# Gated convolution and gated linear recurrence block with gated embedding projection

A Trainium2 kernel in Tile, and a series of changes to it. Each change is traced through the code, then its result is given.

The kernel walks a flat list of weight chunks; each fp32 chunk is split into a rounded part and a remainder, and three matmuls per operand pair accumulate into PSUM banks. When a group of chunks ends, a generator epilogue is added to `active`, and `advance()` resumes every active generator once per position of the main loop, so elementwise work, transposes through DRAM and the recurrence in `hgrn` run beside the matmuls. `hgrn` forms its score matrix `a` level by level over halved blocks, copying masked PSUM products into SBUF. Three pool phases share the space, and the last section normalises and stores each half of the tokens. Tiles of one tag share a fixed number of slots, and the framework orders overlapping accesses and slot reuse with semaphores it generates itself.

## The inputs

The reference program's inputs, by name, type and shape:

~~~text
x: float32 [1, 256, 2048]
p: float32 [1, 1, 256, 256]
norm_mix_g: float32 [1, 2048]
w_in: float32 [1, 2048, 12288]
conv_w: float32 [1, 3, 1024]
lb_param: float32 [1, 1024]
hg_norm_g: float32 [1, 1024]
w_a_out: float32 [1, 1024, 2048]
w_b_out: float32 [1, 1024, 2048]
w_o: float32 [1, 2048, 2048]
ple_norm_g: float32 [1, 2048]
w_ple_gate: float32 [1, 2048, 2048]
w_ple_proj: float32 [1, 256, 2048]
final_norm_g: float32 [2048]
~~~

## The kernel

This version passes the check below.

~~~python
from contextlib import ExitStack
import numpy as np
import concourse.bass as bass
import concourse.tile as tile
from concourse import mybir
from concourse._compat import with_exitstack
F32 = mybir.dt.float32
F32R = mybir.dt.float32r
AF = mybir.ActivationFunctionType
ALU = mybir.AluOpType
PSUM = bass.MemoryType.PSUM
P = 128
T = 256
NT = T // P
D = 2048
KT = D // P
DC = 1024
DR = 1024
NH = 8
CW = 512
PLE = 256
EPS = 1e-6
WARM = 6
LB_FLOOR = 1e-30
LB_MAX = 1.0 - 1e-6
SCAN = 64
LEVELS = [128, 64, 32, 16, 8, 4]
_FIELD = {"c": 0, "b": 2, "xa": 4, "za": 6, "q": 8, "f": 10, "iv": 12, "og": 14, "ga": 16, "gb": 20}
IN_ORDER = [(n, j) for j in range(2) for n in ("f", "q", "iv", "og", "c", "xa", "za", "b")]
IN_ORDER += [(n, j) for j in range(4) for n in ("ga", "gb")]
PRM_GMIX, PRM_GPLE, PRM_GHG, PRM_LB, PRM_CONV = 0, 16, 32, 40, 48
PRM_N = 72
PAD_CONST, PAD_SMALL = 8, 64
@with_exitstack
def hybrid_kernel(ctx, tc, xT, x, pT, prm, gfin, masks, w_in, w_a, w_b, w_o, w_pg, w_pp, out):
    nc = tc.nc
    const = ctx.enter_context(tc.tile_pool(name="const", bufs=1))
    wp = ctx.enter_context(tc.tile_pool(name="wp", bufs=1))
    small = ctx.enter_context(tc.tile_pool(name="small", bufs=1))
    ps = ctx.enter_context(tc.tile_pool(name="ps", bufs=1, space=PSUM))
    big = ctx.enter_context(tc.tile_pool(name="big", bufs=1))
    dram = ctx.enter_context(tc.tile_pool(name="dram", bufs=1, space=bass.MemoryType.DRAM))
    pools, closers = {}, {}
    def open_pool(name, side):
        closers[name] = ExitStack()
        pools[name] = closers[name].enter_context(
            tc.tile_pool(name=name, bufs=1, side=side, reuse_waits="tile")
        )
    def close_pool(name):
        closers.pop(name).close()
        del pools[name]
    open_pool("branch", "right")
    open_pool("tmp1", "right")
    state = {"tmp": "tmp1"}
    uid = [0]
    def nm(s):
        uid[0] += 1
        return f"{s}_{uid[0]}"
    def t4(tag="t4", bufs=None):
        bufs = bufs or {"tmp1": 8, "tmp2": 5, "tmp3": 5}[state["tmp"]]
        return pools[state["tmp"]].tile([P, 1024], F32, tag=tag, bufs=bufs, name=nm(tag))
    def bank(tag):
        return ps.tile([P, CW], F32, tag=tag, bufs=4, name=nm(tag))
    def sc(n, tag="sc", bufs=12):
        return small.tile([P, n], F32, tag=tag, bufs=bufs, name=nm(tag))
    stream = []
    loaded = {}
    parts = {}
    def load(pos):
        w, g, c = stream[pos]
        if pos // 2 not in loaded:
            raw = wp.tile([P, 2, 2 * CW], F32, tag="raw", bufs=3, name=nm("raw"))
            loaded[pos // 2] = raw
            if FIRST <= pos < FIRST + 4:
                for i in range(2):
                    nc.sync.dma_start(out=raw[:, i, :], in_=w[g, :, c + i, :])
            elif pos >= FIRST:
                nc.sync.dma_start(out=raw, in_=w[g, :, c : c + 2, :])
        return loaded[pos // 2]
    def load_first(pos, queues):
        w, g, c = stream[pos]
        n = 2 * CW // len(queues)
        for i, eng in enumerate(queues):
            eng.dma_start(out=load(pos)[:, pos % 2, i * n : (i + 1) * n], in_=w[g, :, c, i * n : (i + 1) * n])
    def split(pos, halves=(0, 1)):
        w, g, c = stream[pos]
        src = load(pos)[:, pos % 2, :]
        pool, n = (pools["late"], 6) if (pos - state.get("late", len(steps))) % 10 < 6 and "late" in state else (wp, 4)
        if pos not in parts:
            parts[pos] = tuple(
                pool.tile([P, 2 * CW], F32R, tag=tag, bufs=n, name=nm(tag)) for tag in ("whi", "wlo")
            )
        hi, lo = parts[pos]
        s = slice(halves[0] * CW, (halves[-1] + 1) * CW)
        a = nc.scalar.activation(out=hi[:, s], in_=src[:, s], func=AF.Copy)
        v = nc.vector.tensor_tensor(
            out=lo[:, s], in0=src[:, s], in1=hi[:, s].bitcast(F32), op=ALU.subtract
        )
        state["splits"] = (a.ins, v.ins)
    groups = []
    groups += [("PP", j, w_pp, j, "pT") for j in range(4)]
    for n, (kind, j) in enumerate(IN_ORDER):
        groups.append((kind, j, w_in, n, "hT"))
        if kind == "gb":
            groups.append(("A", j, w_a, j, "yaT"))
            groups.append(("B", j, w_b, j, "ybT"))
    groups += [("O", j, w_o, j, "mT") for j in range(4)]
    groups += [("PG", j, w_pg, j, "x1T") for j in range(4)]
    steps = []
    active, done = [], 0
    for gi, (kind, j, w, g, op) in enumerate(groups):
        for c in range(w.shape[2]):
            stream.append((w, g, c))
            steps.append((gi, c))
    last_group = len(steps) - w_pg.shape[2]
    LEAD, AHEAD = 3, 4
    TOKENS, NORM = 10, 13
    FIRST = 6
    praw = t4()[:, : 2 * T]
    w0 = load(0)
    for k in range(2):
        s = slice(k * CW, (k + 1) * CW)
        nc.sync.dma_start(out=praw[:, k * T : (k + 1) * T], in_=pT[:, k, :])
        for eng, part in ((nc.scalar, slice(0, 64)), (nc.sync, slice(64, P))):
            eng.dma_start(out=w0[part, 0, s], in_=w_pp[0, part, 0, s])
    load_first(1, (nc.sync,))
    prm_t = const.tile([P, PRM_N], F32, name="prm_t")
    nc.sync.dma_start(out=prm_t, in_=prm)
    if PAD_CONST:
        nc.gpsimd.memset(const.tile([P, PAD_CONST], F32, name="pad"), 0.0)
    if PAD_SMALL:
        nc.gpsimd.memset(small.tile([P, PAD_SMALL], F32, name="pad_small"), 0.0)
    mhalf = const.tile([P, 8], F32, name="mhalf")
    nc.gpsimd.memset(mhalf, -0.5)
    nc.scalar.activation(out=sc(8, "table", 1), in_=mhalf, func=AF.Exp)
    carry = const.tile([P, 1024], F32, name="carry")
    nc.gpsimd.memset(carry, 1.0)
    nc.gpsimd.memset(carry.rearrange("p (n c) -> p n c", c=SCAN)[:, :, 0:1], 0.0)
    mask_t = const.tile([P, len(LEVELS) + 4, P], mybir.dt.int32, name="mask_t")
    def gain(base, k):
        return prm_t[:, base + k : base + k + 1]
    def operand(pool, tag, n):
        return tuple(pool.tile([P, n, T], F32R, tag=tag + x, bufs=1, name=nm(tag + x)) for x in "hl")
    class Joined:
        def __init__(self):
            self.of = []
        def __getitem__(self, at):
            p, k, t = at
            return self.of[k // 4][p, k % 4, t]
    def put(op, k, src, scale=None):
        hi, lo = op[0][:, k, :], op[1][:, k, :]
        if scale is None:
            nc.scalar.activation(out=hi, in_=src, func=AF.Copy)
            nc.vector.tensor_tensor(out=lo, in0=src, in1=hi.bitcast(F32), op=ALU.subtract)
        else:
            nc.scalar.activation(out=hi, in_=src, func=AF.Identity, scale=scale)
            nc.vector.scalar_tensor_tensor(
                out=lo, in0=src, scalar=scale, in1=hi.bitcast(F32), op0=ALU.mult, op1=ALU.subtract
            )
    def rsqrt_of(ss, n, width, tag):
        v = sc(n, tag + "v", 2)
        nc.vector.tensor_scalar(
            out=v, in0=ss, scalar1=1.0 / width, scalar2=EPS, op0=ALU.mult, op1=ALU.add
        )
        r = sc(n, tag + "r", 2)
        nc.gpsimd.tensor_tensor(out=r, in0=v, in1=mhalf[:, :n], op=ALU.pow)
        return r
    def blocks(ap):
        return ap.rearrange("p (c b e) -> p c b e", b=4, e=32)
    def spread(ap, t):
        return ap.rearrange("p (b c t e) -> p t c b e", b=4, c=4, t=NT)[:, t]
    def turned(src, lag, dst=None):
        d = dram.tile([P, 4, T], F32, tag="turn", bufs=3, name=nm("turn"))
        to = d.rearrange("(b i) a x -> a i b x", b=4)
        for a in range(4):
            nc.sync.dma_start(out=to[a], in_=src[32 * a : 32 * a + 32, :].rearrange("i (b x) -> i b x", b=4))
        yield
        nc.sync.dma_start(out=src, in_=d.rearrange("p a x -> p (a x)"))
        for _ in range(lag):
            yield
        dst = t4() if dst is None else dst
        nc.vector.transpose(
            out=dst.rearrange("p (k a e) -> p a k e", a=4, e=32), in_=src.rearrange("p (a k e) -> p a k e", a=4, e=32)
        )
        return dst
    def scaled(psum, dst, turn=False):
        for t in range(NT):
            nc.scalar.activation(
                out=spread(dst, t) if turn else dst[:, t * CW : (t + 1) * CW],
                in_=blocks(psum[t]) if turn else psum[t], func=AF.Identity,
                scale=state["rstd1"][:, t : t + 1],
            )
    def sig(psum, dst):
        for t in range(NT):
            nc.scalar.activation(
                out=dst[:, t * CW : (t + 1) * CW], in_=psum[t], func=AF.Sigmoid,
                scale=state["rstd1"][:, t : t + 1],
            )
    def times(psum, other, dst):
        for t in range(NT):
            s = slice(t * CW, (t + 1) * CW)
            nc.vector.scalar_tensor_tensor(
                out=dst[:, s], in0=psum[t], scalar=state["rstd1_2"][:, t : t + 1], in1=other[:, s],
                op0=ALU.mult, op1=ALU.mult,
            )
    def plain_times(psum, other, dst):
        for t in range(NT):
            nc.vector.tensor_tensor(
                out=spread(dst, t), in0=blocks(psum[t]), in1=blocks(other[:, t * CW : (t + 1) * CW]), op=ALU.mult
            )
    def segments(ap):
        return ap.rearrange("p (h k s c) -> p h k s c", h=4, k=2, c=SCAN)
    def ep_f(j, psum):
        fl = t4()
        scaled(psum, fl, True)
        sn = yield from turned(fl, 4)
        sg = t4()
        nc.scalar.activation(out=sg, in_=sn, func=AF.Sigmoid)
        yield
        nc.scalar.activation(out=sn, in_=sn, func=AF.Sigmoid, scale=-1.0)
        kT = t4("kT", 1)
        one, low = (state[n][:, j * 4 : j * 4 + 4] for n in ("oml", "lbm"))
        for h in range(4):
            s = slice(h * T, (h + 1) * T)
            nc.vector.tensor_scalar(
                out=sg[:, s], in0=sg[:, s], scalar1=one[:, h : h + 1], scalar2=low[:, h : h + 1],
                op0=ALU.mult, op1=ALU.add,
            )
        yield
        for h in range(4):
            s = slice(h * T, (h + 1) * T)
            nc.vector.tensor_scalar(
                out=kT[:, s], in0=sn[:, s], scalar1=one[:, h : h + 1], scalar2=None, op0=ALU.mult
            )
        yield
        yield
        lf, last = t4(), sc(8, "lfl", 2)
        lv, fv = segments(lf), segments(sg)
        nc.gpsimd.memset(lv[:, :, 1, :, 0:1], 0.0)
        nc.scalar.activation(out=lv[:, :, 0], in_=fv[:, :, 0], func=AF.Ln)
        nc.scalar.activation(
            out=lv[:, :, 1, :, 1:], in_=fv[:, :, 1, :, : SCAN - 1], func=AF.Ln
        )
        nc.scalar.activation(
            out=last.rearrange("p (h s) -> p h s", h=4), in_=fv[:, :, 1, :, SCAN - 1], func=AF.Ln
        )
        yield
        yield
        b, tot = t4("b", 1), sc(16, "tot", 2)
        nc.vector.tensor_tensor_scan(
            out=b, data0=carry, data1=lf, initial=0.0, op0=ALU.mult, op1=ALU.add
        )
        yield
        bv, tv = segments(b), tot.rearrange("p (h k s) -> p h k s", h=4, k=2)
        nc.vector.tensor_copy(out=tv[:, :, 0], in_=bv[:, :, 0, :, SCAN - 1])
        nc.vector.tensor_tensor(
            out=tv[:, :, 1], in0=bv[:, :, 1, :, SCAN - 1],
            in1=last.rearrange("p (h s) -> p h s", h=4), op=ALU.add,
        )
        state["kT", j], state["b", j], state["tot", j] = kT, b, tot
    def ep_q(j, psum):
        sg, qt = t4(), t4()
        sig(psum, sg)
        plain_times(psum, sg, qt)
        state["qT", j] = yield from turned(qt, 5, t4("qT", 1))
    def ep_iv(j, psum):
        v = t4("v", 1)
        scaled(psum, v)
        state["v", j] = v
        yield
    def ep_og(j, psum):
        sg, o = t4(), t4("og", 1)
        sig(psum, sg)
        times(psum, sg, o)
        state["og", j] = o
        yield
        yield from hgrn(j)
    def hgrn(j):
        kT, qT, b, tot, v, og = (state[n, j] for n in ("kT", "qT", "b", "tot", "v", "og"))
        tmp = pools["tmp1"]
        made = [0]
        def new_X():
            n, made[0] = made[0], made[0] + 1
            X = t4("X", 2) if n % 4 < 2 else pools["branch"].tile(
                [P, 1024], F32, tag=f"ybT{'hl'[n % 2]}{j}", bufs=1, name=nm("X")
            )
            return X.rearrange("p (w h t) -> p w h t", w=2, h=4)
        a = tmp.tile([P, 2, 4, P], F32, tag="a", bufs=1, name=nm("a"))
        nc.gpsimd.memset(a, 0.0)
        both = tmp.tile([P, 4, P], F32, tag="both", bufs=1, name=nm("both"))
        nc.gpsimd.memset(both, 0.0)
        aoff = tmp.tile([P, 4, P], F32, tag="aoff", bufs=1, name=nm("aoff"))
        def heads(ap):
            return ap.rearrange("p (h t) -> p h t", h=4)
        def quarters(B):
            for r in range(0, P, 32):
                c = {128: (r // 64 ^ 1) * 64, 64: r ^ 32}.get(B, r)
                n = max(B // 2, 32)
                yield slice(r, r + 32), slice(c, c + n)
        def products(bk, key, query, B, at=None):
            for h in range(4):
                for r, c in quarters(B):
                    nc.tensor.matmul(
                        heads(bk)[r, h, c if at is None else slice(at, at + 32)], key(h)[:, r], query(h)[:, c],
                        start=True, stop=True, tile_position=(0, r.start),
                    )
        def keep(dst, mask, src, at=None):
            if at is None:
                nc.vector.copy_predicated(
                    out=dst, data=src, mask=mask_t[:, mask : mask + 1, :].to_broadcast([P, 4, P])
                )
                return
            n = P // 32
            nc.vector.copy_predicated(
                out=dst.rearrange("p h (n c) -> p h n c", n=n),
                data=src[:, :, at : at + 32].rearrange("p h (n c) -> p h n c", n=1).to_broadcast([P, 4, n, 32]),
                mask=mask_t[:, mask : mask + 1, :].rearrange("p h (n c) -> p h n c", n=n).to_broadcast([P, 4, n, 32]),
            )
        def halves(ap, B):
            r = ap.rearrange("p (n two h) -> p n two h", two=2, h=B // 2)
            return r[:, :, 0, :], r[:, :, 1, :]
        def tiles(ap, B):
            return ap.rearrange("p (h k n two c) -> p h k n two c", h=4, k=2, two=2, c=B // 2)
        def combine(e, B):
            X = new_X()
            ev, kv, qv = tiles(e, B), tiles(kT, B), tiles(qT, B)
            xv = X.rearrange("p w h (n two c) -> p w h n two c", two=2, c=B // 2)
            for w, blk, half, src, eng in (
                (0, 0, 0, kv, nc.vector), (0, 1, 1, kv, nc.gpsimd),
                (1, 1, 0, qv, nc.vector), (1, 0, 1, qv, nc.gpsimd),
            ):
                eng.tensor_tensor(
                    out=xv[:, w, :, :, half, :], in0=ev[:, :, blk, :, half, :], in1=src[:, :, blk, :, half, :],
                    op=ALU.mult,
                )
            return X
        def level(B):
            n, h = 1024 // B, B // 2
            e = t4()
            bl, br = halves(b, B)
            el, er = halves(e, B)
            if B > SCAN:
                nc.scalar.activation(out=el, in_=halves(y, B)[0], func=AF.Exp, scale=-1.0)
                nc.scalar.activation(out=er, in_=br, func=AF.Exp)
            else:
                ref = bl[:, :, h - 1 : h].to_broadcast([P, n, h])
                nc.vector.tensor_tensor(out=el, in0=bl, in1=ref, op=ALU.subtract)
                nc.gpsimd.tensor_tensor(out=er, in0=br, in1=ref, op=ALU.subtract)
                nc.scalar.activation(out=el, in_=el, func=AF.Exp, scale=-1.0)
                nc.scalar.activation(out=er, in_=er, func=AF.Exp)
            return combine(e, B)
        y = t4("y", 1)
        nc.vector.tensor_tensor(
            out=y.rearrange("p (n c) -> p n c", c=SCAN), in0=b.rearrange("p (n c) -> p n c", c=SCAN),
            in1=tot.rearrange("p (n o) -> p n o", o=1).to_broadcast([P, 16, SCAN]), op=ALU.subtract,
        )
        yield
        if j == 0:
            m = lambda i: mask_t[:, i, :]
            for out, a0, a1, op in ((0, 0, 1, ALU.max), (1, 0, 7, ALU.mult), (0, 0, 6, ALU.mult), (0, 0, 8, ALU.max)):
                nc.vector.tensor_tensor(out=m(out), in0=m(a0), in1=m(a1), op=op)
        Xs = []
        for i in range(2, len(LEVELS)):
            Xs.append(level(LEVELS[i]))
            yield
            yield
            if i % 2:
                yield
        bk = bank("s")
        for i, X in enumerate(Xs):
            products(bk, lambda h: X[:, 0, h, :], lambda h: X[:, 1, h, :], LEVELS[2 + i], 32 * i)
        Xs = [level(LEVELS[0])]
        yield
        yield
        for i in range(4):
            keep(both, 2 + i, heads(bk), 32 * i)
        Xs.append(level(LEVELS[1]))
        yield
        yield
        yield
        e = t4()
        el, er = halves(e, P)
        yl, yr = halves(y, P)
        nc.vector.tensor_tensor(
            out=el, in0=yl,
            in1=tot.rearrange("p (n s) -> p n s", s=2)[:, :, 1:2].to_broadcast([P, 8, SCAN]), op=ALU.subtract,
        )
        nc.scalar.activation(out=el, in_=el, func=AF.Exp, scale=-1.0)
        nc.scalar.activation(out=er, in_=yr, func=AF.Exp, scale=-1.0)
        X = new_X()
        ev, kv, qv = (z.rearrange("p (h k t) -> p h k t", h=4, k=2) for z in (e, kT, qT))
        nc.vector.tensor_tensor(out=X[:, 0], in0=ev[:, :, 0], in1=kv[:, :, 0], op=ALU.mult)
        nc.gpsimd.tensor_tensor(out=X[:, 1], in0=ev[:, :, 1], in1=qv[:, :, 1], op=ALU.mult)
        f, rf = (t4()[:, :512] for _ in range(2))
        bl, br = halves(b, 2)
        nc.vector.tensor_tensor(
            out=f.rearrange("p (n c) -> p n c", c=1), in0=br, in1=bl, op=ALU.subtract
        )
        nc.scalar.activation(out=f, in_=f, func=AF.Exp)
        nc.vector.reciprocal(out=rf[:, :256], in_=f[:, :256])
        yield
        nc.vector.reciprocal(out=rf[:, 256:], in_=f[:, 256:])
        yield
        k2, q2 = tiles(kT, 2), tiles(qT, 2)
        fv, rv = (z.rearrange("p (h k n) -> p h k n", h=4, k=2) for z in (f, rf))
        for blk in range(2):
            kk, qq = k2[:, :, blk, :, 1 - blk, 0], q2[:, :, blk, :, 1 - blk, 0]
            nc.vector.tensor_tensor(out=kk, in0=kk, in1=rv[:, :, blk], op=ALU.mult)
            nc.gpsimd.tensor_tensor(out=qq, in0=qq, in1=fv[:, :, blk], op=ALU.mult)
            nc.vector.copy_predicated(
                out=a[:, blk],
                mask=mask_t[:, len(LEVELS) + blk : len(LEVELS) + blk + 1, :].to_broadcast([P, 4, P]), data=both,
            )
        yield
        yield
        bo = bank("s")
        for h in range(4):
            for r in range(0, P, 32):
                nc.tensor.matmul(
                    heads(bo)[r : r + 32, h, :], X[:, 0, h, r : r + 32], X[:, 1, h, :], start=True, stop=True,
                    tile_position=(0, r),
                )
        bk = [bank("s") for _ in range(2)]
        for i, X in enumerate(Xs):
            products(bk[0], lambda h: X[:, 0, h, :], lambda h: X[:, 1, h, :], LEVELS[i])
        for blk in range(2):
            kk, qq = (z.rearrange("p (h k t) -> p h k t", h=4, k=2)[:, :, blk, :] for z in (kT, qT))
            products(bk[blk], lambda h: kk[:, h, :], lambda h: qq[:, h, :], 2, 0 if blk else None)
        yield
        yield
        nc.scalar.activation(out=aoff.rearrange("p h t -> p (h t)"), in_=bo, func=AF.Copy)
        keep(a[:, 0], 0, heads(bk[0]))
        keep(a[:, 1], 1, heads(bk[0]))
        keep(a[:, 1], len(LEVELS) + 3, heads(bk[1]), 0)
        yield
        yield
        o = [bank("s") for _ in range(2)]
        for h in range(4):
            hs = slice(h * P, (h + 1) * P)
            nc.tensor.matmul(o[0][:, hs], a[:, 0, h, :], v[:, h * P : (h + 1) * P], start=True, stop=True)
            nc.tensor.matmul(o[1][:, hs], aoff[:, h, :], v[:, h * P : (h + 1) * P], start=True, stop=False)
            nc.tensor.matmul(
                o[1][:, hs], a[:, 1, h, :], v[:, CW + h * P : CW + (h + 1) * P], start=False, stop=True
            )
        yield
        sq, yb = t4(), t4()
        ss = sc(8, "ssh", 2)
        for n in range(8):
            t, h = n // 4, n % 4
            if n == 4:
                yield
            nc.scalar.activation(
                out=sq[:, n * P : (n + 1) * P], in_=o[t][:, h * P : (h + 1) * P], func=AF.Square,
                scale=state["rstd1"][:, t : t + 1], accum_out=ss[:, n : n + 1],
            )
        for t in range(NT):
            s = slice(t * CW, (t + 1) * CW)
            nc.vector.tensor_tensor(out=yb[:, s], in0=og[:, s], in1=o[t], op=ALU.mult)
        yield
        rh = rsqrt_of(ss, 8, P, "rh")
        yield
        for n in range(8):
            t, h = n // 4, n % 4
            if n == 4:
                yield
            nc.scalar.activation(
                out=spread(sq, t)[:, h], in_=yb[:, n * P : (n + 1) * P].rearrange("p (b e) -> p b e", e=32),
                func=AF.Identity, scale=rh[:, n : n + 1],
            )
        yb = yield from turned(sq, 3)
        for x, part in zip("hl", state["ybT"]):
            part.of.append(
                pools["branch"].tile([P, 4, T], F32R, tag=f"ybT{x}{j}", bufs=1, name=nm("ybT" + x))
            )
        for i in range(4):
            k = j * 4 + i
            put(state["ybT"], k, yb[:, i * T : (i + 1) * T], gain(PRM_GHG, k))
            if i == 1:
                yield
    def ep_c(j, psum):
        c = t4()
        for t in range(NT):
            nc.scalar.activation(
                out=c[:, t * CW : (t + 1) * CW], in_=psum[t], func=AF.Identity,
                scale=state["rstd1_2"][:, t : t + 1],
            )
        state["c", j] = c
        yield
    def ep_xa(j, psum):
        cx = t4()
        plain_times(psum, state["c", j], cx)
        cxT = yield from turned(cx, 4)
        cv = t4("cv", 1)
        for h in range(2):
            for i in range(2):
                n = h * 2 + i
                k = j * 4 + n
                d, s = cv[:, n * T : (n + 1) * T], cxT[:, n * T : (n + 1) * T]
                def w(tap):
                    c = PRM_CONV + tap * 8 + k
                    return prm_t[:, c : c + 1]
                nc.scalar.activation(out=d, in_=s, func=AF.Identity, scale=w(2))
                for tap, to, fr, n_ in (
                    (1, 1, 0, P - 1), (1, P, P + 1, P - 1), (1, T - 1, P - 1, 1),
                    (0, 2, 0, P - 2), (0, P, P + 2, P - 2), (0, T - 2, P - 1, 1), (0, T - 1, P - 2, 1),
                ):
                    if (tap, to) == (0, 2):
                        yield
                        yield
                    nc.vector.scalar_tensor_tensor(
                        out=d[:, to : to + n_], in0=s[:, fr : fr + n_], scalar=w(tap), in1=d[:, to : to + n_],
                        op0=ALU.mult, op1=ALU.add,
                    )
                if n < 3:
                    yield
                    yield
        state["cv", j] = cv
    def ep_za(j, psum):
        sg, zs = t4(), t4()
        sig(psum, sg)
        times(psum, sg, zs)
        state["zs", j] = zs
        yield
    def ep_b(j, psum):
        bz = t4()
        plain_times(psum, state["zs", j], bz)
        ya = yield from turned(bz, 4)
        nc.vector.tensor_tensor(out=ya, in0=state["cv", j], in1=ya, op=ALU.mult)
        yield
        hi, lo = (x[:, j * 4 : (j + 1) * 4, :].rearrange("p k t -> p (k t)") for x in state["yaT"])
        nc.scalar.activation(out=hi, in_=ya, func=AF.Copy)
        nc.vector.tensor_tensor(out=lo, in0=ya, in1=hi.bitcast(F32), op=ALU.subtract)
    def ep_ga(j, psum):
        g = t4("ga", 2)
        sig(psum, g)
        state["ga", j] = g
        yield
    def ep_gb(j, psum):
        g = t4("gb", 2)
        sig(psum, g)
        state["gb", j] = g
        yield
    def ep_a(j, psum):
        g = state["ga", j]
        for t in range(NT):
            s = slice(t * CW, (t + 1) * CW)
            nc.vector.tensor_tensor(out=g[:, s], in0=g[:, s], in1=psum[t], op=ALU.mult)
        yield
    def ep_bb(j, psum):
        ga, gb = state["ga", j], state["gb", j]
        for t in range(NT):
            s = slice(t * CW, (t + 1) * CW)
            nc.vector.tensor_tensor(out=gb[:, s], in0=gb[:, s], in1=psum[t], op=ALU.mult)
        m = t4()
        for t in range(NT):
            s = slice(t * CW, (t + 1) * CW)
            (nc.vector if j == 3 else nc.gpsimd).tensor_tensor(
                out=spread(m, t), in0=blocks(ga[:, s]), in1=blocks(gb[:, s]), op=ALU.add
            )
        m = yield from turned(m, 3)
        k = j * 4
        hi, lo = (x[:, k : k + 4, :].rearrange("p k t -> p (k t)") for x in state["mT"])
        nc.scalar.activation(out=hi, in_=m, func=AF.Copy)
        nc.vector.tensor_tensor(out=lo, in0=m, in1=hi.bitcast(F32), op=ALU.subtract)
    def ep_o(j, psum):
        xs = state["x"]
        x1 = t4()
        for t in range(NT):
            d = xs[:, t, j * CW : (j + 1) * CW]
            nc.vector.tensor_tensor(out=d, in0=d, in1=psum[t], op=ALU.add)
            nc.scalar.activation(out=spread(x1, t), in_=blocks(d), func=AF.Copy)
        turn = turned(x1, 2)
        next(turn)
        yield
        junk = t4()
        next(turn)
        for t in range(NT):
            nc.scalar.activation(
                out=junk[:, t * CW : (t + 1) * CW], in_=xs[:, t, j * CW : (j + 1) * CW], func=AF.Square,
                accum_out=state["ss2"][:, t * 4 + j : t * 4 + j + 1],
            )
        yield
        x1 = yield from turn
        for c in range(4):
            put(state["x1T"], j * 4 + c, x1[:, c * T : (c + 1) * T], gain(PRM_GPLE, j * 4 + c))
        if j == 3:
            tot = sc(2, "tot2", 1)
            nc.vector.tensor_reduce(
                out=tot, in_=state["ss2"].rearrange("p (t j) -> p t j", t=NT),
                axis=mybir.AxisListType.X, op=ALU.add,
            )
            state["rstd2"] = rsqrt_of(tot, NT, D, "r2")
    def ep_pp(j, psum):
        pw, d = t4(), dram.tile([P, 1024], F32, tag="kept", bufs=4, name=nm("kept"))
        for t in range(NT):
            state["evicted"] = nc.scalar.activation(
                out=pw[:, t * CW : (t + 1) * CW], in_=psum[t], func=AF.Copy
            ).ins
        state["kept", j] = d
        for _ in range(6):
            yield
        nc.sync.dma_start(out=d, in_=pw)
    def ep_pg(j, psum):
        xs, pw, gt = state["x"], state["pw", j], t4()
        junk = t4()
        for t in range(NT):
            s = slice(t * CW, (t + 1) * CW)
            d = xs[:, t, j * CW : (j + 1) * CW]
            nc.scalar.activation(
                out=gt[:, s], in_=psum[t], func=AF.Sigmoid, scale=state["rstd2"][:, t : t + 1]
            )
            nc.vector.tensor_tensor(out=gt[:, s], in0=gt[:, s], in1=pw[:, s], op=ALU.mult)
            nc.vector.tensor_tensor(out=d, in0=d, in1=gt[:, s], op=ALU.add)
            nc.scalar.activation(
                out=junk[:, s], in_=d, func=AF.Square,
                scale=D**-0.5, accum_out=state["ss3"][:, t * 6 + j : t * 6 + j + 1],
            )
        yield
        for t in range(NT):
            d = xs[:, t, j * CW : (j + 1) * CW]
            nc.gpsimd.tensor_tensor(out=d, in0=d, in1=state["gfin"][:, j * CW : (j + 1) * CW], op=ALU.mult)
    def last_half(t, h, psum):
        xs, pw, ss, n = state["x"], state["pw", 3], state["ss3"], CW // 2
        gt = t4()[:, :n]
        d = xs[:, t, 3 * CW + h * n : 3 * CW + (h + 1) * n]
        nc.scalar.activation(out=gt, in_=psum, func=AF.Sigmoid, scale=state["rstd2"][:, t : t + 1])
        nc.vector.tensor_tensor(
            out=gt, in0=gt, in1=pw[:, t * CW + h * n : t * CW + (h + 1) * n], op=ALU.mult
        )
        nc.vector.tensor_tensor(out=d, in0=d, in1=gt, op=ALU.add)
        nc.vector.scalar_tensor_tensor(
            out=gt, in0=d, scalar=1.0 / D, in1=d, op0=ALU.mult, op1=ALU.mult,
            accum_out=ss[:, t * 6 + 3 + h : t * 6 + 4 + h],
        )
    def sums_so_far(t):
        tot = state["tot3", t] = sc(1, "tot3", 2)
        ss = state["ss3"]
        nc.vector.tensor_tensor(
            out=ss[:, t * 6 + 3 : t * 6 + 4], in0=ss[:, t * 6 + 3 : t * 6 + 4],
            in1=ss[:, t * 6 + 5 : t * 6 + 6], op=ALU.add,
        )
        nc.vector.tensor_reduce(
            out=tot, in_=ss[:, t * 6 : t * 6 + 4], axis=mybir.AxisListType.X, op=ALU.add
        )
    def last_norm(t):
        xs, r, tot = state["x"], sc(1, "r3", 2), state["tot3", t]
        nc.vector.tensor_tensor(out=tot, in0=tot, in1=state["ss3"][:, t * 6 + 4 : t * 6 + 5], op=ALU.add)
        nc.gpsimd.tensor_tensor(out=r, in0=tot, in1=mhalf[:, :1], op=ALU.pow)
        for q in (2, 0, 3, 1):
            s = slice(q * CW, (q + 1) * CW)
            d = xs[:, t, s]
            if q < 2:
                nc.scalar.activation(out=d, in_=d, func=AF.Identity, scale=r)
            elif q == 2:
                nc.vector.tensor_scalar(out=d, in0=d, scalar1=r, scalar2=None, op0=ALU.mult)
            else:
                nc.vector.scalar_tensor_tensor(
                    out=d, in0=d, scalar=r, in1=state["gfin"][:, s], op0=ALU.mult, op1=ALU.mult
                )
            (nc.scalar if q == 1 else nc.sync).dma_start(out=out[:, t, s], in_=d)
    def ep_last(t, halves):
        last_half(t, 0, halves[0])
        sums_so_far(t)
        last_half(t, 1, halves[1])
        last_norm(t)
        yield
    epilogues = {
        "f": ep_f, "q": ep_q, "iv": ep_iv, "og": ep_og, "c": ep_c, "xa": ep_xa, "za": ep_za, "b": ep_b,
        "ga": ep_ga, "gb": ep_gb, "A": ep_a, "B": ep_bb, "O": ep_o, "PG": ep_pg, "PP": ep_pp,
    }
    state["hT"] = operand(big, "x", KT)
    state["yaT"] = operand(pools["branch"], "yaT", DC // P)
    state["ybT"] = Joined(), Joined()
    state["pT"] = tuple(z[:, :2, :] for z in state["yaT"])
    xraw = [t4() for _ in range(4)]
    def load_x(c):
        n = 2 * (c % 2)
        nc.sync.dma_start(
            out=xraw[c // 2].rearrange("p (k t) -> p k t", k=4)[:, n : n + 2, :],
            in_=xT[:, 2 * c : 2 * c + 2, :],
        )
    for c in range(4):
        load_first(c + 2, (nc.sync,))
        load_x(c)
    warm = pools["tmp1"].tile([P, 4, P], F32, tag="both", bufs=1, name="warm")
    nc.vector.memset(warm[:, :2, :], 0.0)
    warm = warm[:, :2, :].rearrange("p h t -> p (h t)").bitcast(mybir.dt.bfloat16)
    wb = bank("s")
    for _ in range(WARM):
        nc.tensor.matmul(wb, warm[:, :P], warm, start=True, stop=True)
    def put_x(k):
        put(state["hT"], k, xraw[k // 4][:, (k % 4) * T : (k % 4 + 1) * T], gain(PRM_GMIX, k))
    xtok = []
    def load_tokens(q):
        if q == 0:
            state["ss1"] = sc(2 * NT, "ss1", 1)
        xtok.append(t4())
        nc.sync.dma_start(out=xtok[q], in_=x[:, q // 2, (q % 2) * 1024 : (q % 2 + 1) * 1024])
    def add_squares(q):
        tc.keep_in_program_order(nc.scalar.activation(
            out=xtok[q], in_=xtok[q], func=AF.Square, accum_out=state["ss1"][:, q : q + 1]
        ))
    def norm_of_x():
        tot = sc(NT, "tot1", 1)
        nc.vector.tensor_reduce(
            out=tot, in_=state["ss1"].rearrange("p (t h) -> p t h", t=NT),
            axis=mybir.AxisListType.X, op=ALU.add,
        )
        r = state["rstd1"] = rsqrt_of(tot, NT, D, "r1")
        state["rstd1_2"] = sc(NT, "r1s", 1)
        nc.vector.tensor_tensor(out=state["rstd1_2"], in0=r, in1=r, op=ALU.mult)
    def begin():
        lb = prm_t[:, PRM_LB : PRM_LB + NH]
        sh, ex, rc, sm, lba = (sc(NH, f"lb{i}", 1) for i in range(5))
        tc.keep_in_program_order(nc.vector.tensor_tensor(out=sh, in0=lb, in1=lb, op=ALU.subtract))
        tc.keep_in_program_order(nc.scalar.activation(out=ex, in_=sh, func=AF.Exp))
        nc.vector.reciprocal(out=rc, in_=ex)
        nc.vector.tensor_tensor(out=sm, in0=ex, in1=rc, op=ALU.mult)
        nc.vector.tensor_tensor(out=lba, in0=sm, in1=sm, op=ALU.subtract)
        lbc, lbm, oml = (sc(NH, f"lc{i}", 1) for i in range(3))
        nc.vector.tensor_scalar(
            out=lbc, in0=lba, scalar1=0.0, scalar2=LB_MAX, op0=ALU.max, op1=ALU.min
        )
        nc.vector.tensor_scalar(out=lbm, in0=lbc, scalar1=LB_FLOOR, scalar2=None, op0=ALU.max)
        nc.vector.tensor_scalar(
            out=oml, in0=lbc, scalar1=-1.0, scalar2=1.0, op0=ALU.mult, op1=ALU.add
        )
        state["lbm"], state["oml"] = lbm, oml
    def second_part():
        close_pool("tmp1")
        open_pool("m", "left")
        open_pool("tmp2", "right")
        state["tmp"] = "tmp2"
        state["mT"] = operand(pools["m"], "m", KT)
    def residual(j):
        for t in range(NT):
            s = slice(j * CW, (j + 1) * CW)
            nc.sync.dma_start(out=state["x"][:, t, s], in_=x[:, t, s])
    def load_gfin():
        g = state["gfin"] = pools["tmp3"].tile([P, D], F32, name="gfin_t")
        nc.sync.dma_start(out=g, in_=gfin.partition_broadcast(P))
    def put_p(k):
        hi, lo = (z[:, k, :] for z in state["pT"])
        src = praw[:, k * T : (k + 1) * T]
        nc.vector.tensor_copy(out=hi, in_=src)
        nc.vector.tensor_tensor(out=lo, in0=src, in1=hi.bitcast(F32), op=ALU.subtract)
    def load_projection(j):
        pw = state["pw", j] = t4("pw", 2)
        nc.sync.dma_start(out=pw, in_=state["kept", j])
    def third_part():
        close_pool("tmp2")
        close_pool("branch")
        open_pool("tmp3", "right")
        state["tmp"] = "tmp3"
        xs = pools["tmp3"].tile([P, NT, D], F32, name="xs")
        state["x"] = xs
        residual(0)
        state["ss2"] = sc(8, "ss2", 1)
        state["ss3"] = sc(12, "ss3", 1)
        nc.gpsimd.memset(state["ss3"].rearrange("p (t j) -> p t j", t=NT)[:, :, 5:6], EPS)
    def step(e):
        with ExitStack() as order:
            for i in state["splits"] if done < len(steps) else ():
                order.enter_context(tc.issue_after(i))
            try:
                next(e)
            except StopIteration:
                active.remove(e)
    def advance():
        for e in list(active):
            step(e)
    def finish():
        while active:
            advance()
    def ahead(pos):
        return LEAD + min(max(pos - (last_group - 20), 0) // 4, 5)
    def product(psum, op, k, t, hi, lo, first, last, which=(0, 1, 2)):
        oh, ol = (x[:, k, t * P : (t + 1) * P] for x in op)
        for n in which:
            a, b = ((oh, hi), (oh, lo), (ol, hi))[n]
            nc.tensor.matmul(psum, a, b, start=first and n == 0, stop=last and n == 2)
    psum = None
    for pos, (gi, c) in enumerate(steps[:last_group]):
        kind, j, w, g, opname = groups[gi]
        nch = w.shape[2]
        if kind == "PG" and j == 0 and c == 0:
            close_pool("m")
            open_pool("late", "left")
            state["late"] = done
        order = ExitStack()
        if 1 <= pos <= 4:
            order.enter_context(tc.issue_after(state["evicted"]))
        while done < min(pos + 1 + ahead(pos), len(steps)):
            if done == 0:
                for i in range(2):
                    put_p(i)
                    split(done, (i,))
            else:
                for k in range(2 * (done - 4), min(2 * (done - 4) + 2, KT)) if done >= 4 else ():
                    put_x(k)
                split(done)
            done += 1
        order.close()
        if 2 <= pos < 6:
            load_x(pos + 2)
        if pos == 4:
            begin()
        if 0 <= pos - NORM < 4:
            add_squares(pos - NORM)
        if pos == NORM + 3:
            norm_of_x()
        if pos == NORM + 4:
            active.append(ep_f(0, waiting))
            step(active[-1])
            nc.sync.dma_start(out=mask_t, in_=masks)
        if c == 0:
            psum = [bank("s" if kind == "PP" and j > 1 else "g") for _ in range(NT)]
        hi, lo = parts.pop(pos)
        for i in range(2):
            k = 2 * c + i
            s = slice(i * CW, (i + 1) * CW)
            for n in ((0,), (2,), (1,)) if pos == 0 and i == 0 else ((0, 1, 2),):
                for t in range(NT):
                    product(psum[t], state[opname], k, t, hi[:, s], lo[:, s], k == 0, k == 2 * nch - 1, n)
        if kind == "PG" and j == 0 and c < 2:
            advance()
        for q in range(done, min(done + AHEAD, len(steps)) if pos >= FIRST else 0):
            load(q)
        if 0 <= pos - TOKENS < 4:
            load_tokens(pos - TOKENS)
        if kind != "PG" or j or c >= 2:
            advance()
        if kind == "O" and j == 0 and c == nch - 3:
            finish()
            third_part()
        if kind == "O" and j > 0 and c == 1:
            residual(j)
        if kind == "O" and j == 2 and c == 4:
            load_gfin()
        if kind == "PG" and c == 4:
            load_projection(j)
            if j == 2:
                load_projection(3)
        if c == nch - 1:
            if kind == "f" and j == 0:
                waiting = psum
            if kind == "ga" and j == 0:
                finish()
                second_part()
            if kind == "O" and j == 0:
                state["x1T"] = operand(big, "x", KT)
            if kind == "f" and j == 0:
                continue
            active.append(epilogues[kind](j, psum))
            step(active[-1])
    nlast = len(steps) - last_group
    for t, halves in ((0, (0, 1)), (1, (0,)), (1, (1,))):
        bk, n = bank("g"), CW // 2
        for c in range(nlast):
            if done < len(steps):
                split(done)
                done += 1
            hi, lo = parts[last_group + c]
            for i in range(2):
                k = 2 * c + i
                s = slice(i * CW + halves[0] * n, i * CW + (halves[-1] + 1) * n)
                product(bk[:, : len(halves) * n], state["x1T"], k, t, hi[:, s], lo[:, s], k == 0, k == KT - 1)
            if c % 2:
                advance()
        if t == 0:
            active.append(ep_last(t, [bk[:, h * n : (h + 1) * n] for h in halves]))
        else:
            last_half(t, halves[0], bk[:, :n])
            if halves[0] == 0:
                sums_so_far(t)
    last_norm(1)
    finish()
    close_pool("tmp3")
    close_pool("late")
def _chunks(w):
    k, n = w.shape
    v = w.reshape(k // 256, 2, P, n // CW, CW)
    return np.ascontiguousarray(v.transpose(3, 2, 0, 1, 4)).reshape(n // CW, P, k // 256, 2 * CW)
def _features(v):
    return v.reshape(-1, P).T
def _level_masks():
    s, t = np.meshgrid(np.arange(P), np.arange(P), indexing="ij")
    levels = [(s // B == t // B) & (s % B // (B // 2) != t % B // (B // 2)) for B in LEVELS]
    rest = s // 2 == t // 2
    m = levels + [(s < t) & ~rest, (s > t) & ~rest, (s <= t) & rest, (s >= t) & rest]
    return np.ascontiguousarray(np.stack(m, 1).astype(np.int32))
def _in_order(v):
    return np.concatenate([v[:P], v[: P - 1 : -1]], 0)
def kernel(**inputs):
    import concourse.bacc as bacc
    from concourse.bass_utils import run_bass_kernel_spmd
    a = {k: np.asarray(v) for k, v in inputs.items()}
    x2, p2 = _in_order(a["x"].reshape(T, D)), _in_order(a["p"].reshape(T, PLE))
    w_in = a["w_in"].reshape(D, -1)
    cols = np.concatenate([np.arange((_FIELD[n] + j) * CW, (_FIELD[n] + j + 1) * CW) for n, j in IN_ORDER])
    prm = np.concatenate(
        [
            _features(a["norm_mix_g"].reshape(-1)),
            _features(a["ple_norm_g"].reshape(-1)),
            _features(a["hg_norm_g"].reshape(-1)),
            _features(a["lb_param"].reshape(-1)),
            _features(a["conv_w"].reshape(-1)),
        ],
        1,
    )
    arrays = {
        "xT": np.ascontiguousarray(x2.reshape(T, KT, P).transpose(2, 1, 0)),
        "x": np.ascontiguousarray(x2.reshape(NT, P, D).transpose(1, 0, 2)),
        "pT": np.ascontiguousarray(p2.reshape(T, PLE // P, P).transpose(2, 1, 0)),
        "prm": np.ascontiguousarray(prm),
        "gfin": np.ascontiguousarray(a["final_norm_g"].reshape(D)),
        "masks": _level_masks(),
        "w_in": _chunks(w_in[:, cols]),
        "w_a": _chunks(a["w_a_out"].reshape(DC, D)),
        "w_b": _chunks(a["w_b_out"].reshape(DR, D)),
        "w_o": _chunks(a["w_o"].reshape(D, D)),
        "w_pg": _chunks(a["w_ple_gate"].reshape(D, D)),
        "w_pp": _chunks(a["w_ple_proj"].reshape(PLE, D)),
    }
    nc = bacc.Bacc("TRN2", target_bir_lowering=False, num_devices=1)
    args = [
        nc.dram_tensor(f"in_{n}", v.shape, mybir.dt.from_np(v.dtype), kind="ExternalInput").ap()
        for n, v in arrays.items()
    ]
    out = nc.dram_tensor("out_0", (P, NT, D), F32, kind="ExternalOutput").ap()
    with tile.TileContext(nc) as tc:
        hybrid_kernel(tc, *args, out)
    r = run_bass_kernel_spmd(nc, [{f"in_{n}": v for n, v in arrays.items()}], core_ids=[0])
    got = r.results[0]["out_0"]
    return _in_order(got.transpose(1, 0, 2).reshape(T, D)).reshape(1, T, D)
~~~

## The check

Each version is built for the chip and then run in the instruction-level simulator with its race detector on. The run must end, and the outputs must be finite and agree with the reference within bounds. A version can fail by a data race (a PSUM bank conflict among them), a semaphore race, a deadlock, NaN or inf, wrong values, a read of memory that it has not written, or a refusal by the build. The simulator fills memory that was never written with NaN and refuses most reads of bytes that still belong to an earlier tile. Tile gives a tile its slot at its first write; tiles of one tag take their slots in the order in which the code first writes them, while other ready work may be reordered; a deadlock over slots is found when the kernel is built.

## Change 1, to the kernel above

~~~diff
--- before.py
+++ after.py
@@ -117,12 +117,8 @@
     TOKENS, NORM = 10, 13
     FIRST = 6
     praw = t4()[:, : 2 * T]
-    w0 = load(0)
-    for k in range(2):
-        s = slice(k * CW, (k + 1) * CW)
-        nc.sync.dma_start(out=praw[:, k * T : (k + 1) * T], in_=pT[:, k, :])
-        for eng, part in ((nc.scalar, slice(0, 64)), (nc.sync, slice(64, P))):
-            eng.dma_start(out=w0[part, 0, s], in_=w_pp[0, part, 0, s])
+    nc.sync.dma_start(out=praw.rearrange("p (k t) -> p k t", k=2), in_=pT)
+    load_first(0, (nc.scalar, nc.sync))
     load_first(1, (nc.sync,))
     prm_t = const.tile([P, PRM_N], F32, name="prm_t")
     nc.sync.dma_start(out=prm_t, in_=prm)
~~~

The change loads pT into praw with one DMA in place of two, and loads the first weight chunk through load_first by column halves on the scalar and sync queues instead of by partition halves. Two things are to be checked: whether the two load_first(0) transfers fill all of raw's slice that split(0) reads, and whether the rearranged view of praw places pT's two blocks where put_p reads them.

`load_first` computes `n = 2 * CW // len(queues)`, which is 1024 // 2 = 512 for two queues. It calls `load(0)`, which takes a `raw` tile and starts no DMA, because position 0 lies below `FIRST = 6`. The scalar queue then fills `raw[:, 0, 0:512]` and the sync queue `raw[:, 0, 512:1024]`, each on all 128 partitions and from the same columns of `w[g, :, c]`. The main loop calls `split(done, (i,))` for i = 0 and 1, which reads columns 0:512 and 512:1024 of that same tile. All 1024 columns are written, and each read waits for the DMA that wrote its half.

`pT` has shape [128, 2, 256], and `praw` is 512 columns wide. The view `"p (k t) -> p k t"` with k=2 puts element (p, k, t) at column 256·k + t. `put_p(k)` reads `praw[:, k * T : (k + 1) * T]`, columns 256·k to 256·k + 255, so block k of `pT` is what it finds there.

Verdict: it passes the check.

Result: the version passed the check.

## Change 2, to the kernel above

~~~diff
--- before.py
+++ after.py
@@ -646,18 +646,22 @@
         xs, r, tot = state["x"], sc(1, "r3", 2), state["tot3", t]
         nc.vector.tensor_tensor(out=tot, in0=tot, in1=state["ss3"][:, t * 6 + 4 : t * 6 + 5], op=ALU.add)
         nc.gpsimd.tensor_tensor(out=r, in0=tot, in1=mhalf[:, :1], op=ALU.pow)
-        for q in (2, 0, 3, 1):
-            s = slice(q * CW, (q + 1) * CW)
+        n = CW // 2
+        for eng, q0, q1, queue in (
+            (nc.vector, 4, 5, nc.sync), (nc.vector, 5, 6, nc.sync), (nc.scalar, 0, 2, nc.sync),
+            (nc.vector, 6, 8, nc.sync), (nc.scalar, 2, 4, nc.scalar),
+        ):
+            s = slice(q0 * n, q1 * n)
             d = xs[:, t, s]
-            if q < 2:
-                nc.scalar.activation(out=d, in_=d, func=AF.Identity, scale=r)
-            elif q == 2:
-                nc.vector.tensor_scalar(out=d, in0=d, scalar1=r, scalar2=None, op0=ALU.mult)
-            else:
+            if q0 >= 6:
                 nc.vector.scalar_tensor_tensor(
                     out=d, in0=d, scalar=r, in1=state["gfin"][:, s], op0=ALU.mult, op1=ALU.mult
                 )
-            (nc.scalar if q == 1 else nc.sync).dma_start(out=out[:, t, s], in_=d)
+            elif eng is nc.scalar:
+                nc.scalar.activation(out=d, in_=d, func=AF.Identity, scale=r)
+            else:
+                nc.vector.tensor_scalar(out=d, in0=d, scalar1=r, scalar2=None, op0=ALU.mult)
+            queue.dma_start(out=out[:, t, s], in_=d)
     def ep_last(t, halves):
         last_half(t, 0, halves[0])
         sums_so_far(t)
~~~

The change makes last_norm scale and store each token half in five pieces instead of four, with the third column quarter cut in two. Two things are to be checked: whether the five (q0, q1) ranges cover every column of xs[:, t] and out[:, t] exactly once, and whether state["gfin"] multiplies in last_norm exactly those columns that ep_pg leaves without it.

With `n = CW // 2` = 256, the pairs become column ranges: (4, 5) is 1024:1280, (5, 6) is 1280:1536, (0, 2) is 0:512, (6, 8) is 1536:2048 and (2, 4) is 512:1024. Sorted, these run from 0 to 2048 with no gap and no overlap. Each iteration scales `d = xs[:, t, s]` by `r` in place through exactly one branch, then stores the same slice to `out[:, t, s]`. Every column is scaled once and stored once, and the store waits for the write it reads.

The branch `if q0 >= 6:` is tested first and holds for one pair, 1536:2048, which multiplies by `state["gfin"][:, s]`. `last_group` leaves out the final eight steps, those of "PG" with j = 3, so `ep_pg` runs for j = 0, 1, 2 and multiplies columns 0:1536 by the gain. `last_half` handles 1536:2048 and applies no gain. The two sets meet at 1536, so each column receives the gain once.

Verdict: it passes the check.

Result: the version passed the check.

## Change 3, on top of change 2

~~~diff
--- before.py
+++ after.py
@@ -20,7 +20,7 @@
 CW = 512
 PLE = 256
 EPS = 1e-6
-WARM = 6
+WARM = 10
 LB_FLOOR = 1e-30
 LB_MAX = 1.0 - 1e-6
 SCAN = 64
@@ -117,12 +117,8 @@
     TOKENS, NORM = 10, 13
     FIRST = 6
     praw = t4()[:, : 2 * T]
-    w0 = load(0)
-    for k in range(2):
-        s = slice(k * CW, (k + 1) * CW)
-        nc.sync.dma_start(out=praw[:, k * T : (k + 1) * T], in_=pT[:, k, :])
-        for eng, part in ((nc.scalar, slice(0, 64)), (nc.sync, slice(64, P))):
-            eng.dma_start(out=w0[part, 0, s], in_=w_pp[0, part, 0, s])
+    nc.sync.dma_start(out=praw.rearrange("p (k t) -> p k t", k=2), in_=pT)
+    load_first(0, (nc.scalar, nc.sync))
     load_first(1, (nc.sync,))
     prm_t = const.tile([P, PRM_N], F32, name="prm_t")
     nc.sync.dma_start(out=prm_t, in_=prm)
@@ -293,29 +289,23 @@
         def heads(ap):
             return ap.rearrange("p (h t) -> p h t", h=4)
         def quarters(B):
-            for r in range(0, P, 32):
-                c = {128: (r // 64 ^ 1) * 64, 64: r ^ 32}.get(B, r)
-                n = max(B // 2, 32)
-                yield slice(r, r + 32), slice(c, c + n)
-        def products(bk, key, query, B, at=None):
+            n = max(B // 2, 32)
+            for r in range(P // n):
+                c = r ^ 1 if B >= 64 else r
+                yield slice(r * n, (r + 1) * n), slice(c * n, (c + 1) * n)
+        def products(bk, key, query, B):
             for h in range(4):
                 for r, c in quarters(B):
                     nc.tensor.matmul(
-                        heads(bk)[r, h, c if at is None else slice(at, at + 32)], key(h)[:, r], query(h)[:, c],
-                        start=True, stop=True, tile_position=(0, r.start),
+                        heads(bk)[r, h, c], key(h)[:, r], query(h)[:, c], start=True, stop=True,
+                        tile_position=(0, r.start),
                     )
-        def keep(dst, mask, src, at=None):
-            if at is None:
+        def keep(dst, mask, src, B):
+            for r, c in quarters(B):
                 nc.vector.copy_predicated(
-                    out=dst, data=src, mask=mask_t[:, mask : mask + 1, :].to_broadcast([P, 4, P])
+                    out=dst[r, :, c], data=src[r, :, c],
+                    mask=mask_t[r, mask : mask + 1, c].to_broadcast([r.stop - r.start, 4, c.stop - c.start]),
                 )
-                return
-            n = P // 32
-            nc.vector.copy_predicated(
-                out=dst.rearrange("p h (n c) -> p h n c", n=n),
-                data=src[:, :, at : at + 32].rearrange("p h (n c) -> p h n c", n=1).to_broadcast([P, 4, n, 32]),
-                mask=mask_t[:, mask : mask + 1, :].rearrange("p h (n c) -> p h n c", n=n).to_broadcast([P, 4, n, 32]),
-            )
         def halves(ap, B):
             r = ap.rearrange("p (n two h) -> p n two h", two=2, h=B // 2)
             return r[:, :, 0, :], r[:, :, 1, :]
@@ -355,29 +345,28 @@
             in1=tot.rearrange("p (n o) -> p n o", o=1).to_broadcast([P, 16, SCAN]), op=ALU.subtract,
         )
         yield
-        if j == 0:
-            m = lambda i: mask_t[:, i, :]
-            for out, a0, a1, op in ((0, 0, 1, ALU.max), (1, 0, 7, ALU.mult), (0, 0, 6, ALU.mult), (0, 0, 8, ALU.max)):
-                nc.vector.tensor_tensor(out=m(out), in0=m(a0), in1=m(a1), op=op)
-        Xs = []
-        for i in range(2, len(LEVELS)):
-            Xs.append(level(LEVELS[i]))
+        Xs = [level(LEVELS[0])]
+        yield
+        yield
+        Xs.append(level(LEVELS[1]))
+        yield
+        yield
+        yield
+        for i in range(0, len(LEVELS), 2):
+            bks = [bank("s") for _ in range(2)]
+            for n, X in enumerate(Xs):
+                products(bks[n], lambda h: X[:, 0, h, :], lambda h: X[:, 1, h, :], LEVELS[i + n])
+            more = i + 2 < len(LEVELS)
+            Xs = [level(LEVELS[i + 2])] if more else []
             yield
             yield
-            if i % 2:
+            for n, bk in enumerate(bks):
+                keep(both, i + n, heads(bk), LEVELS[i + n])
+            if more:
+                Xs.append(level(LEVELS[i + 3]))
                 yield
-        bk = bank("s")
-        for i, X in enumerate(Xs):
-            products(bk, lambda h: X[:, 0, h, :], lambda h: X[:, 1, h, :], LEVELS[2 + i], 32 * i)
-        Xs = [level(LEVELS[0])]
-        yield
-        yield
-        for i in range(4):
-            keep(both, 2 + i, heads(bk), 32 * i)
-        Xs.append(level(LEVELS[1]))
-        yield
-        yield
-        yield
+                yield
+                yield
         e = t4()
         el, er = halves(e, P)
         yl, yr = halves(y, P)
@@ -415,24 +404,21 @@
         yield
         bo = bank("s")
         for h in range(4):
-            for r in range(0, P, 32):
+            for r in range(2):
+                rows = slice(r * 64, (r + 1) * 64)
                 nc.tensor.matmul(
-                    heads(bo)[r : r + 32, h, :], X[:, 0, h, r : r + 32], X[:, 1, h, :], start=True, stop=True,
-                    tile_position=(0, r),
+                    heads(bo)[rows, h, :], X[:, 0, h, rows], X[:, 1, h, :], start=True, stop=True,
+                    tile_position=(0, r * 64),
                 )
         bk = [bank("s") for _ in range(2)]
-        for i, X in enumerate(Xs):
-            products(bk[0], lambda h: X[:, 0, h, :], lambda h: X[:, 1, h, :], LEVELS[i])
         for blk in range(2):
             kk, qq = (z.rearrange("p (h k t) -> p h k t", h=4, k=2)[:, :, blk, :] for z in (kT, qT))
-            products(bk[blk], lambda h: kk[:, h, :], lambda h: qq[:, h, :], 2, 0 if blk else None)
-        yield
-        yield
-        nc.scalar.activation(out=aoff.rearrange("p h t -> p (h t)"), in_=bo, func=AF.Copy)
-        keep(a[:, 0], 0, heads(bk[0]))
-        keep(a[:, 1], 1, heads(bk[0]))
-        keep(a[:, 1], len(LEVELS) + 3, heads(bk[1]), 0)
-        yield
+            products(bk[blk], lambda h: kk[:, h, :], lambda h: qq[:, h, :], 2)
+        yield
+        yield
+        nc.vector.tensor_copy(out=aoff.rearrange("p h t -> p (h t)"), in_=bo)
+        for blk in range(2):
+            keep(a[:, blk], len(LEVELS) + 2 + blk, heads(bk[blk]), 2)
         yield
         o = [bank("s") for _ in range(2)]
         for h in range(4):
~~~

The change merges the opening loads, lengthens the warm-up, and gives each hgrn level its own bank, with products and keep working block by block on unmerged masks. Two things are to be checked: whether keep reads only the blocks of each bank that products wrote for the same B, and whether the masks used for both and a together select every required position of a.

`quarters(B)` gives blocks of `n = max(B // 2, 32)` rows and columns. For B = 128 these are two 64 × 64 blocks across the diagonal; for B = 64, four 32 × 32 blocks with `c = r ^ 1`; for 32 and below, four 32 × 32 blocks on the diagonal. `products` writes `heads(bk)[r, h, c]` over that list for all four heads. `keep` reads `src[r, :, c]` over the same list, and each call passes the same `LEVELS[i + n]`, or 2, that the bank's `products` call had. No unwritten column is read.

Mask i selects pairs in one block of B = LEVELS[i] but in different halves, which lie inside those blocks. The six levels together fill `both` wherever s // 2 != t // 2. The unchanged `copy_predicated` takes s < t into `a[:, 0]` and s > t into `a[:, 1]`. Masks 8 and 9 add s <= t and s >= t inside a pair. That completes both triangles with their diagonals, and the memset leaves the rest of `a` zero.

Verdict: it passes the check.

Result: the version passed the check.

## Change 4, on top of change 1

~~~diff
--- before.py
+++ after.py
@@ -368,8 +368,6 @@
         Xs = [level(LEVELS[0])]
         yield
         yield
-        for i in range(4):
-            keep(both, 2 + i, heads(bk), 32 * i)
         Xs.append(level(LEVELS[1]))
         yield
         yield
@@ -411,24 +409,21 @@
         yield
         bo = bank("s")
         for h in range(4):
-            for r in range(0, P, 32):
+            for r in range(2):
+                rows = slice(r * 64, (r + 1) * 64)
                 nc.tensor.matmul(
-                    heads(bo)[r : r + 32, h, :], X[:, 0, h, r : r + 32], X[:, 1, h, :], start=True, stop=True,
-                    tile_position=(0, r),
+                    heads(bo)[rows, h, :], X[:, 0, h, rows], X[:, 1, h, :], start=True, stop=True,
+                    tile_position=(0, r * 64),
                 )
         bk = [bank("s") for _ in range(2)]
-        for i, X in enumerate(Xs):
-            products(bk[0], lambda h: X[:, 0, h, :], lambda h: X[:, 1, h, :], LEVELS[i])
         for blk in range(2):
             kk, qq = (z.rearrange("p (h k t) -> p h k t", h=4, k=2)[:, :, blk, :] for z in (kT, qT))
-            products(bk[blk], lambda h: kk[:, h, :], lambda h: qq[:, h, :], 2, 0 if blk else None)
-        yield
-        yield
-        nc.scalar.activation(out=aoff.rearrange("p h t -> p (h t)"), in_=bo, func=AF.Copy)
-        keep(a[:, 0], 0, heads(bk[0]))
-        keep(a[:, 1], 1, heads(bk[0]))
-        keep(a[:, 1], len(LEVELS) + 3, heads(bk[1]), 0)
-        yield
+            products(bk[blk], lambda h: kk[:, h, :], lambda h: qq[:, h, :], 2)
+        yield
+        yield
+        nc.vector.tensor_copy(out=aoff.rearrange("p h t -> p (h t)"), in_=bo)
+        for blk in range(2):
+            keep(a[:, blk], len(LEVELS) + 2 + blk, heads(bk[blk]), 2)
         yield
         o = [bank("s") for _ in range(2)]
         for h in range(4):
~~~

The change removes the level copies into both and the top-level products in hgrn, uses 64-row matmuls into bo, and fills a's remaining entries through one keep call per blk. Two things are to be checked: whether keep with fourth argument 2 reads the columns of bk[blk] that products wrote, and whether every LEVELS product in Xs still reaches a.

`keep` is still declared `def keep(dst, mask, src, at=None)`, so the fourth argument 2 is a column offset. The call takes `src[:, :, at : at + 32]`, columns 2 to 33 of every head on all 128 partitions. `products(bk[blk], ..., 2)` now passes no `at`; with B = 2, `quarters` pairs rows r to r + 31 with the same columns, for r = 0, 32, 64, 96. On partitions 32 to 63 the bank is written only in columns 32 to 63, and on 64 to 127 nowhere below column 64. `bk[0]` is the eighth tile of tag "s" on four banks, after `wb`, four PP banks, the small-level `bk` and `bo`. The first `keep` into `a` therefore reads bytes that still belong to an earlier tile.

The `Xs` products are a second fault. No line copies the four small levels into `both`, which stays zero, and no matmul takes the operands of levels 128 and 64, so `a` lacks all six levels. That shows only when outputs are compared; the read of `bk[0]` stops the run first.

Verdict: it reads memory that it has not written, or goes out of bounds.

Result: the version read memory that it had not written, or went out of bounds.

~~~text
RuntimeError: Attempt to read data for psum tensor s_252_1462 (id: 26) accessed memory that's potentially conflicting with
  - s_42_230 (line 63, id: 8)
~~~

## Change 5, on top of change 2

~~~diff
--- before.py
+++ after.py
@@ -20,7 +20,7 @@
 CW = 512
 PLE = 256
 EPS = 1e-6
-WARM = 6
+WARM = 10
 LB_FLOOR = 1e-30
 LB_MAX = 1.0 - 1e-6
 SCAN = 64
@@ -117,12 +117,8 @@
     TOKENS, NORM = 10, 13
     FIRST = 6
     praw = t4()[:, : 2 * T]
-    w0 = load(0)
-    for k in range(2):
-        s = slice(k * CW, (k + 1) * CW)
-        nc.sync.dma_start(out=praw[:, k * T : (k + 1) * T], in_=pT[:, k, :])
-        for eng, part in ((nc.scalar, slice(0, 64)), (nc.sync, slice(64, P))):
-            eng.dma_start(out=w0[part, 0, s], in_=w_pp[0, part, 0, s])
+    nc.sync.dma_start(out=praw.rearrange("p (k t) -> p k t", k=2), in_=pT)
+    load_first(0, (nc.scalar, nc.sync))
     load_first(1, (nc.sync,))
     prm_t = const.tile([P, PRM_N], F32, name="prm_t")
     nc.sync.dma_start(out=prm_t, in_=prm)
@@ -375,8 +371,9 @@
         for i in range(4):
             keep(both, 2 + i, heads(bk), 32 * i)
         Xs.append(level(LEVELS[1]))
-        yield
-        yield
+        for blk in range(2):
+            yield
+            keep(a[:, blk], len(LEVELS) + blk, both)
         yield
         e = t4()
         el, er = halves(e, P)
@@ -391,26 +388,26 @@
         ev, kv, qv = (z.rearrange("p (h k t) -> p h k t", h=4, k=2) for z in (e, kT, qT))
         nc.vector.tensor_tensor(out=X[:, 0], in0=ev[:, :, 0], in1=kv[:, :, 0], op=ALU.mult)
         nc.gpsimd.tensor_tensor(out=X[:, 1], in0=ev[:, :, 1], in1=qv[:, :, 1], op=ALU.mult)
-        f, rf = (t4()[:, :512] for _ in range(2))
+        fr, one = t4(), t4()[:, :512]
+        f, rf = fr[:, :512], fr[:, 512:]
         bl, br = halves(b, 2)
         nc.vector.tensor_tensor(
             out=f.rearrange("p (n c) -> p n c", c=1), in0=br, in1=bl, op=ALU.subtract
         )
+        nc.scalar.activation(out=rf, in_=f, func=AF.Exp, scale=-1.0)
         nc.scalar.activation(out=f, in_=f, func=AF.Exp)
-        nc.vector.reciprocal(out=rf[:, :256], in_=f[:, :256])
-        yield
-        nc.vector.reciprocal(out=rf[:, 256:], in_=f[:, 256:])
+        yield
+        nc.vector.tensor_tensor(out=one, in0=f, in1=rf, op=ALU.mult)
+        nc.vector.scalar_tensor_tensor(out=rf, in0=one, scalar=2.0, in1=rf, op0=ALU.subtract, op1=ALU.mult)
         yield
         k2, q2 = tiles(kT, 2), tiles(qT, 2)
         fv, rv = (z.rearrange("p (h k n) -> p h k n", h=4, k=2) for z in (f, rf))
         for blk in range(2):
             kk, qq = k2[:, :, blk, :, 1 - blk, 0], q2[:, :, blk, :, 1 - blk, 0]
-            nc.vector.tensor_tensor(out=kk, in0=kk, in1=rv[:, :, blk], op=ALU.mult)
+            nc.vector.scalar_tensor_tensor(
+                out=kk, in0=kk, scalar=-1.0, in1=rv[:, :, blk], op0=ALU.mult, op1=ALU.mult
+            )
             nc.gpsimd.tensor_tensor(out=qq, in0=qq, in1=fv[:, :, blk], op=ALU.mult)
-            nc.vector.copy_predicated(
-                out=a[:, blk],
-                mask=mask_t[:, len(LEVELS) + blk : len(LEVELS) + blk + 1, :].to_broadcast([P, 4, P]), data=both,
-            )
         yield
         yield
         bo = bank("s")
@@ -490,6 +487,8 @@
         cx = t4()
         plain_times(psum, state["c", j], cx)
         cxT = yield from turned(cx, 4)
+        yield
+        yield
         cv = t4("cv", 1)
         for h in range(2):
             for i in range(2):
~~~

The change merges the opening loads, lengthens the warm-up, moves the masked copies from both into a earlier, replaces the reciprocal with exponentials and a correction step, and adds two yields to ep_xa. Two things are to be checked: whether ep_xa sets state["cv", j] before ep_b(j) reads it, and whether rf's Exp reads f before f is overwritten and the two sign changes cancel.

`turned(cx, 4)` yields five times; the new lines add two, the four tap pairs eight, and the gaps after n = 0, 1, 2 six. After these 21 yields, `state["cv", j] = cv` runs on the 22nd call of `ep_xa`. Its first call comes at the end of xa, and za and b bring eight each, so it has had 17 when `ep_b` gets its first. `ep_b` reads `cv` after the five yields of `turned(bz, 4)`, on its sixth call, five advances later. In that advance `ep_xa` makes call 22, and `for e in list(active)` reaches it before `ep_b`, which was appended later. The entry exists when it is read.

`f` holds d = br - bl when the activation with `scale=-1.0` writes exp(-d) into `rf`, the other half of `fr`. The in-place Exp of `f` follows in the code and is ordered behind that read. The correction gives (f·rf - 2)·rf, which is negative, and `scalar=-1.0` on `kk` negates once more, leaving (2 - f·rf)·rf.

Verdict: it passes the check.

Result: the version passed the check.

## Change 6, on top of change 3

~~~diff
--- before.py
+++ after.py
@@ -632,22 +632,18 @@
         xs, r, tot = state["x"], sc(1, "r3", 2), state["tot3", t]
         nc.vector.tensor_tensor(out=tot, in0=tot, in1=state["ss3"][:, t * 6 + 4 : t * 6 + 5], op=ALU.add)
         nc.gpsimd.tensor_tensor(out=r, in0=tot, in1=mhalf[:, :1], op=ALU.pow)
-        n = CW // 2
-        for eng, q0, q1, queue in (
-            (nc.vector, 4, 5, nc.sync), (nc.vector, 5, 6, nc.sync), (nc.scalar, 0, 2, nc.sync),
-            (nc.vector, 6, 8, nc.sync), (nc.scalar, 2, 4, nc.scalar),
-        ):
-            s = slice(q0 * n, q1 * n)
+        for q in (2, 0, 3, 1):
+            s = slice(q * CW, (q + 1) * CW)
             d = xs[:, t, s]
-            if q0 >= 6:
+            if q < 2:
+                nc.scalar.activation(out=d, in_=d, func=AF.Identity, scale=r)
+            elif q == 2:
+                nc.vector.tensor_scalar(out=d, in0=d, scalar1=r, scalar2=None, op0=ALU.mult)
+            else:
                 nc.vector.scalar_tensor_tensor(
                     out=d, in0=d, scalar=r, in1=state["gfin"][:, s], op0=ALU.mult, op1=ALU.mult
                 )
-            elif eng is nc.scalar:
-                nc.scalar.activation(out=d, in_=d, func=AF.Identity, scale=r)
-            else:
-                nc.vector.tensor_scalar(out=d, in0=d, scalar1=r, scalar2=None, op0=ALU.mult)
-            queue.dma_start(out=out[:, t, s], in_=d)
+            (nc.scalar if q == 1 else nc.sync).dma_start(out=out[:, t, s], in_=d)
     def ep_last(t, halves):
         last_half(t, 0, halves[0])
         sums_so_far(t)
~~~

The change returns last_norm to four CW-wide pieces, scaled and stored in the order 2, 0, 3, 1, with the store of piece 1 on the scalar queue. Two things are to be checked: whether the four slices store every column of out[:, t] once after its scaling by r, and whether each column is multiplied by state["gfin"] exactly once across ep_pg and last_norm.

Each `q` gives `s = slice(q * CW, (q + 1) * CW)` with `CW = 512`, so the order 2, 0, 3, 1 visits 1024:1536, 0:512, 1536:2048 and 512:1024. Together these are the 2048 columns, each once. In every iteration one of three branches multiplies `d` by `r` in place, and the `dma_start` after it reads the same `d`. The framework makes that transfer wait for the scaling, whichever of the scalar and sync queues issues it, so a store never carries an unscaled column.

In `last_norm` only the `else` branch, reached at q = 3, names `state["gfin"]`, for columns 1536:2048. `last_group` drops the last eight steps, so `ep_pg` exists for j = 0, 1, 2 and multiplies columns 0:1536 on its second call. For j = 2 that call comes at c = 1 of the first closing loop, while `ep_last` is appended only when that loop ends. The gain on columns 0:1536 is thus written in the code before `last_norm` scales and stores them, and every column has it once.

Verdict: it passes the check.

Result: the version passed the check.
